# A change to a kernel

A Trainium2 kernel in raw Bass. Each change is traced through the code before it is run; then its result is given, and at the end why.

## The inputs

From the reference program:

~~~python
D_MODEL = 2048
BATCH = 1
SEQ = 128
DEPTH = 2
DEC_BATCH = 1
DEC_SEQ = 128
PAST_LEN = 128
GRID_W = 64
N_MIXERS = 2
N_HEADS = 16
HEAD_DIM = D_MODEL // N_HEADS
NA_ROWS_MAX = 8
NA_COLS = 16
RPB_R = 2 * NA_ROWS_MAX - 1
RPB_C = 2 * NA_COLS - 1
S5_CH = 16
S5_GROUPS = D_MODEL // S5_CH
S5_P = 64
Q_BLOCK = 128
EPS = 1e-6
DT_MIN = 0.001
DT_MAX = 0.1
kernel_name = "hybrid_na_s5_prefix_denoise_step"
_drawn_inputs = setup_inputs
def setup_inputs(seed: int = 0) -> dict:
    key = jax.random.key(seed)
    ks = jax.random.split(key, 32)
    f32 = jnp.float32
    d = D_MODEL
    sd = d ** -0.5
    def nrm(k, shape, s=1.0):
        return jax.random.normal(k, shape, f32) * s
    n_idx = jnp.arange(S5_P, dtype=f32)
    return {
        "x_prompt": nrm(ks[0], (BATCH, SEQ, d)),
        "x_sample": nrm(ks[1], (DEC_BATCH, DEC_SEQ, d)),
        "cache_l0_k": nrm(ks[2], (DEC_BATCH, PAST_LEN, N_HEADS, HEAD_DIM)),
        "cache_l0_v": nrm(ks[3], (DEC_BATCH, PAST_LEN, N_HEADS, HEAD_DIM)),
        "state_l1_s5": nrm(ks[4], (DEC_BATCH, 2, 2, S5_GROUPS, S5_P), 0.5),
        "c": nrm(ks[5], (DEC_BATCH, d)),
        "c_ctx": nrm(ks[6], (d,)),
        "l0_norm_g": 1.0 + nrm(ks[7], (d,), 0.1),
        "l0_w_ada": nrm(ks[8], (d, 3 * d), 0.5 * sd),
        "l0_b_ada": nrm(ks[9], (3 * d,), 0.01),
        "l0_w_in": nrm(ks[10], (d, 4 * d), sd),
        "l0_rpb": nrm(ks[11], (N_HEADS, RPB_R, RPB_C), 0.1),
        "l0_w_out": nrm(ks[12], (d, d), sd),
        "l1_norm_g": 1.0 + nrm(ks[13], (d,), 0.1),
        "l1_w_ada": nrm(ks[14], (d, 3 * d), 0.5 * sd),
        "l1_b_ada": nrm(ks[15], (3 * d,), 0.01),
        "l1_w_in": nrm(ks[16], (d, 2 * d), sd),
        "l1_a_re": -0.5 + nrm(ks[17], (2, S5_GROUPS, S5_P), 0.01),
        "l1_a_im": jnp.pi * n_idx + nrm(ks[18], (2, S5_GROUPS, S5_P), 0.01),
        "l1_log_dt": jax.random.uniform(ks[19], (2, S5_GROUPS), f32,
                                        minval=math.log(DT_MIN), maxval=math.log(DT_MAX)),
        "l1_b_re": nrm(ks[20], (2, S5_GROUPS, S5_P, S5_CH), (2.0 * S5_CH) ** -0.5),
        "l1_b_im": nrm(ks[21], (2, S5_GROUPS, S5_P, S5_CH), (2.0 * S5_CH) ** -0.5),
        "l1_c_re": nrm(ks[22], (2, S5_GROUPS, S5_CH, S5_P), (2.0 * S5_P) ** -0.5),
        "l1_c_im": nrm(ks[23], (2, S5_GROUPS, S5_CH, S5_P), (2.0 * S5_P) ** -0.5),
        "l1_d": nrm(ks[24], (d,)),
        "l1_w_glu": nrm(ks[25], (d, d), sd),
        "l1_b_glu": nrm(ks[26], (d,), 0.01),
        "l1_w_out": nrm(ks[27], (d, d), sd),
        "final_norm_g": 1.0 + nrm(ks[28], (d,), 0.1),
    }
def setup_inputs(seed=0):
    import zlib
    import numpy as np
    out = dict(_drawn_inputs(seed))
    spreads = {}
    factors = {'cache_l0_k': 2.937,
     'l0_b_ada': 4.257,
     'l0_rpb': 64.0,
     'l1_b_ada': 3.047,
     'l1_a_re': 20.615,
     'l1_b_glu': 64.0,
     'l1_c_re': 3.219,
     'l1_c_im': 3.234}
    for name, (base, spread) in spreads.items():
        noise = np.random.default_rng([zlib.crc32(name.encode()), seed]).standard_normal(out[name].shape)
        drawn = base * np.exp(spread * noise) if base else spread * noise
        out[name] = __import__('jax').numpy.asarray(drawn.astype(out[name].dtype))
    for name, factor in factors.items():
        out[name] = (out[name] * factor).astype(out[name].dtype)
    return out
~~~

## The kernel

This version passes the check below. Parts that the changes do not touch are left out, as marked.

~~~python
import math
from contextlib import ExitStack
import concourse.bass as bass
from concourse import mybir
import numpy as np
F32 = mybir.dt.float32
F32R = mybir.dt.float32r
ALU = mybir.AluOpType
ACT = mybir.ActivationFunctionType
AX = mybir.AxisListType.X
P = 128
D = 2048
# ... lines 13 to 16 left out
NCK = KT // CK
# ... lines 18 to 33 left out
B_IN0, B_OUT0, B_IN1, B_GLU, B_OUT1, B_END = 0, 16, 20, 28, 32, 36
A_EARLY = 8
UB = 2 * NCK
NU = B_END * UB
AHEAD = 3
TG = KT // 2
STAGES = (B_IN0, B_OUT0, B_IN1, B_GLU, B_OUT1)
def table_units(n):
    if n < 12:
        steps = ((1, 3, 4, 7, 8), (11, 14, 15, 17, 18), (18, 21, 22, 27, 28))[n % 3] if n else (4, 6, 7, 9, 10)
        return tuple(UB * 4 * (n // 3) + u for u in steps)
    steps = ((2, 5, 6, 8, 9), (9, 11, 12, 14, 15), (16, 18, 19, 21, 22), (23, 25, 26, 28, 29))[n - 12]
    return tuple(UB * B_OUT0 + u for u in steps)
# ... lines 47 to 49 left out
def ada_beside(b):
    if 0 <= b < 12:
        return 8 + b
    if B_OUT0 <= b < B_OUT0 + 4:
        return 20 + b - B_OUT0
    return None
S5_BESIDE = (("u", 0, UB * 22 + 1, 2), ("S", 0, UB * 22 + 3, 9), ("u", 1, UB * 23 + 4, 2), ("S", 1, UB * 23 + 6, 9),
             ("u", 2, UB * 25 + 2, 2))
SCAN_FROM = (UB * 23 + 4, UB * 24 + 7)
# ... lines 59 to 65 left out
def fin_bank(b):
    return 4 if b == B_IN1 else 7
def ada_order(b):
    return sum(ada_beside(x) is not None for x in range(b))
def build(nc, d):
    with ExitStack() as ctx:
# ... lines 72 to 151 left out
        ps = ctx.enter_context(nc.psum_tensor("ps", [P, 8, BN], F32))
# ... lines 153 to 169 left out
        s_tp, s_taff, s_xhi, s_xlo = sem("t_pe"), sem("t_affine"), sem("x_hi"), sem("x_lo")
        s_dve, s_pool = sem("dve_order"), sem("pool_order")
# ... lines 172 to 181 left out
        s_pT, s_pTsb, s_pv, s_og = sem("pT_pe"), sem("pT_sb"), sem("pv"), sem("gated_o")
# ... lines 183 to 198 left out
        s_vec, s_gsig, s_g = sem("vectors_in"), sem("glu_sig"), sem("gated_y")
# ... lines 200 to 203 left out
        def wait_evacuated(eng, b):
            if b < B_OUT0:
                eng.wait_ge(s_evA, NS * (b + 1))
            elif b < B_IN1:
                eng.wait_ge(s_evV, NS * (b - B_OUT0 + 1))
            elif b < B_GLU:
                eng.wait_ge(s_evA, NS * (B_OUT0 + b - B_IN1 + 1))
            else:
                eng.wait_ge(s_evV, NS * (B_IN1 - B_OUT0 + b - B_GLU + 1))
# ... lines 213 to 220 left out
        def _(sp):
# ... lines 222 to 242 left out
            def load_tables():
# ... lines 244 to 251 left out
                sp.wait_ge(s_wused, UB * B_GLU - 4)
# ... lines 253 to 262 left out
            for g in range(B_END * NCK):
                b, c = g // NCK, g % NCK
                if g in (84, 85, 98, 100):
                    half_b_table((84, 85, 98, 100).index(g))
                if g == B_GLU * NCK:
                    load_tables()
                    sp.wait_ge(s_S, NR * NW)
                if g == B_GLU * NCK + 2:
# ... lines 271 to 289 left out
        def _(pool):
# ... lines 291 to 375 left out
            pool.wait_ge(s_og, 8)
# ... lines 377 to 404 left out
            def store_u(w):
                wait_evacuated(pool, B_IN1 + w)
# ... lines 407 to 433 left out
            pool.wait_ge(s_wused, UB * B_GLU)
# ... lines 435 to 458 left out
        def _(pe):
# ... lines 460 to 467 left out
                for i in range(4):
                    last = mm(out[:, 2 * i:2 * i + 2], adasb[:, a % 2, i * P:(i + 1) * P], sel2[:],
                              start=True, stop=True)
                return last
            pe.wait_ge(s_const, 16 * 7)
            pe.wait_ge(s_cond, 1)
            def ada_early(a):
                if a >= 2:
                    pe.wait_ge(s_adasb, a - 1)
                for c in range(NCK):
                    pe.wait_ge(s_raw[c], 16 * (a + 1))
                    last = ada_chunk(4 if a % 2 == 0 else 1, raw[:, c], c)
                    last.then_inc(s_ada0, 1)
            def tables(k):
                for n in range(NQ):
                    units = table_units(n)
                    for half in range(2):
                        if k == units[1] + half:
                            if half == 0:
                                pe.wait_ge(s_btm, 2 * (n + 1))
                                pe.wait_ge(s_xlo, TG * (1 + n // 12))
                                if n >= 3:
                                    pe.wait_ge(s_og, 2 * min(n // 3, 4))
                                if n < 12 and n % 3 == 1:
                                    pe.wait_ge(s_qTsb, 2 * (n // 3 + 1))
                                if n < 12 and n % 3 == 2:
                                    pe.wait_ge(s_kTsb, 2 * (n // 3 + 1))
                                if n >= 1:
                                    pe.wait_ge(s_bandd, n)
                            for r in range(2):
                                for ri in range(2):
                                    c0 = (2 * r + ri) * P
                                    src = bt[:, ri, 4 * half + 2 * r:4 * half + 2 * r + 2].rearrange("p e c -> p (e c)")
                                    last = tr(ps[:, 5 + half, c0:c0 + P], src, ident[:])
                            last.then_inc(s_btT, 1)
                    if k == units[3]:
                        pe.wait_ge(s_ctm, 2 * (n + 1))
                        pe.wait_ge(s_ends, n + 1)
                        pe.wait_ge(s_bs, 2 * n + 1)
                        if n < 12 and n % 3 == 2:
                            pe.wait_ge(s_sub, 3 * (n // 3 + 1))
                        for half in range(2):
                            for ri in range(2):
                                for j in range(4):
                                    lhs = (bbf, bbb)[half][:, ri, 2 * j:2 * j + 2].rearrange("p e c -> p (e c)")
                                    j0 = (0, 2)[half]
                                    rhs = ce[:, ri, j0:j0 + CH].rearrange("p s (j e) c -> p e s j c", e=2)[:, :, :, j]
                                    out = ps[32 * j:32 * j + 32, 5, half * P:(half + 1) * P]
                                    last = mm(out.rearrange("p (e s c) -> p e s c", e=2, c=S5C), lhs, rhs,
                                              start=ri == 0, stop=ri == 1)
                        last.then_inc(s_band, 1)
            for a in range(A_EARLY):
                ada_early(a)
                pe.wait_ge(s_adasb, a + 1)
                last = ada_columns(a, ps[:, 0, 8 * a:8 * a + 8])
            last.then_inc(s_adaE, 1)
            pe.wait_ge(s_adaEout, 1)
            def transposed(i, g):
                n = TG * i + g
# ... lines 527 to 534 stand in the diff
                    for st in range(NS):
                        last = tr(ps[:, 5 + n % 3, (2 * k + st) * P:(2 * k + st + 1) * P],
                                  src[:, st, (2 * g + k) * P:(2 * g + k + 1) * P], ident[:])
                last.then_inc(s_tp, 1)
            def unit(b, u):
                k0 = UB * b + u
                if b in STAGES:
                    pe.wait_ge(s_xlo, TG * STAGES.index(b) + u + 1)
                if u == 0 and b >= 2:
                    wait_evacuated(pe, b - 2)
                pe.wait_ge(s_lo, k0 + 1)
                s = k0 % 4
                for k in range(2):
                    kt = 2 * u + k
                    for st in range(NS):
                        acc = ps[:, 2 * (b % 2) + st]
                        mm(acc, xhi[:, kt, st], whi[:, s, k], start=kt == 0, stop=False)
                        mm(acc, xhi[:, kt, st], wlo[:, k0 // 2 % 4, k0 % 2, k], start=False, stop=False)
                        last = mm(acc, xlo[:, kt, st], whi[:, s, k], start=False, stop=kt == KT - 1)
                last.then_inc(s_wused, 1)
            def q_or_k(src, dst_bank, s):
                for st in range(NS):
                    for h in range(HB):
                        last = tr(ps[:, dst_bank + st, h * P:(h + 1) * P], src[:, st, h * P:(h + 1) * P], ident[:])
                last.then_inc(s, 1)
            def attention(hb, b, u):
                j = b % 4
                if (j, u) == (1, 3):
                    wait_evacuated(pe, 4 * hb)
                    pe.wait_ge(s_bandd, 3 * hb + 1)
                    pe.wait_ge(s_bs, 2 * (3 * hb + 1))
                    if hb >= 1:
                        pe.wait_ge(s_og, 2 * hb)
                    q_or_k(qkvz[:, 0], 5, s_qT)
                if (j, u) == (2, 3):
                    wait_evacuated(pe, 4 * hb + 1)
                    pe.wait_ge(s_qTsb, 2 * (hb + 1))
                    pe.wait_ge(s_bandd, 3 * hb + 2)
                    pe.wait_ge(s_bs, 2 * (3 * hb + 2))
                    q_or_k(qkvz[:, 1], 5, s_kT)
                if (j, u) == (2, 7):
                    pe.wait_ge(s_kTsb, 2 * (hb + 1))
                    pe.wait_ge(s_bs, 2 * (3 * hb + 3))
                    pe.wait_ge(s_attin, 48 * (hb + 1))
                    pe.wait_ge(s_adaout, fins(b))
                    for h in range(HB):
                        c = slice(h * P, (h + 1) * P)
                        mm(ps[:, 5, c], qT[:, 0, c], kT[:, 0, c], start=True, stop=True)
                        mm(ps[:, 6, c], qT[:, 1, c], kT[:, 1, c], start=True, stop=True)
                        last = mm(ps[:, 7, c], qT[:, 1, c], kc_b[:, c], start=True, stop=True)
                    last.then_inc(s_sc, 1)
                if (j, u) == (3, 6):
                    pe.wait_ge(s_prob, 3 * (hb + 1))
                    pe.wait_ge(s_bandd, 3 * hb + 3)
                    pe.wait_ge(s_adaout, fins(b))
                    for i in range(3):
                        for h in range(HB):
                            c = slice(h * P, (h + 1) * P)
                            last = tr(ps[:, 5 + i, c], pr[:, i, c], ident[:])
# ... lines 594 to 603 left out
            def modulation(b, u):
                a0 = ada_beside(b - 1)
                a1 = ada_beside(b)
                if a0 is not None and u == 2:
# ... lines 608 to 610 left out
                    if b % 4 == 3 and b < B_OUT0:
                        pe.wait_ge(s_sub, 3 * (b // 4 + 1))
                    elif 4 <= b < B_OUT0:
# ... lines 614 to 636 left out
                    pe.wait_ge(s_uTsb, 2 * (n - 1))
                for v in range(4):
                    src = u2p[:, 4 * (i // 2) + v]
                    out = ps[:, 5 + n % 2, v * P:(v + 1) * P]
                    if i % 2 == 0:
                        last = tr(out, src, ident[:])
                    else:
                        last = mm(out, src, perm[:], start=True, stop=True)
                last.then_inc(s_uT, 1)
            def s5_sums(w, j):
                if j == 0:
                    pe.wait_ge(s_uTsb, 8 * (w + 1))
                    if w == 0:
                        pe.wait_ge(s_adaout, fins(B_END))
                    if w >= 2:
                        pe.wait_ge(s_bt[w - 2], 16)
                for r in (2 * j, 2 * j + 1) if j < NR // 2 else ():
                    n = NR // 2 * w + j
                    if n >= 2 and r % 2 == 0:
                        pe.wait_ge(s_Ssb, n - 1)
                    if w < 2:
                        h = 2 * w + r // 8
                        if r % 8 == 0:
                            pe.wait_ge(s_bth[h % 2], 16 * (w + 1))
                        table = bth[:, h % 2, r % 8]
                    else:
                        table = (btab2, btab3)[w - 2][:, r]
                    for dr, src in ((0, utf(w)[:, r]), (1, utr[:, r])):
                        out = ps[:, (4, 7)[n % 2], r % 2 * 2 * P:(r % 2 + 1) * 2 * P].rearrange("p (i c) -> p i c", i=2)[
                            :, :, dr * S5P:(dr + 1) * S5P]
                        last = mm(out, src, table[:, :, dr * S5P:(dr + 1) * S5P], start=True, stop=True)
                    last.then_inc(s_S, 1)
                if j >= 1:
                    n = NR // 2 * w + j - 1
                    pe.wait_ge(s_Ssb, n + 1)
                    if n >= 2:
                        pe.wait_ge(s_STsb, n - 1)
                    for k in range(2):
                        for ri in range(2):
                            c0 = (2 * ri + k) * P
                            last = tr(ps[:, 5 + n % 2, c0:c0 + P], ss[:, k, ri * P:(ri + 1) * P], ident[:])
                    last.then_inc(s_ST, 1)
            def s5_outputs(w):
                pe.wait_ge(s_hy, 2 * (w + 1))
                pe.wait_ge(s_hyf, 2 * (w + 1))
                pe.wait_ge(s_ct[w % 2], 16 * (w // 2 + 1))
                pe.wait_ge(s_kd[w % 2], 16 * 8 * (w // 2 + 1))
                for q in range(4):
                    n = 4 * w + q
                    if n >= 2:
                        pe.wait_ge(s_ysb, n - 1)
                    for k in range(4):
                        r = 4 * q + k
                        out = ps[:, 2 + n % 2, k * P:(k + 1) * P]
                        mm(out, utf(w)[:, r], kd[:, w % 2, r], start=True, stop=False)
                        for ri in range(2):
                            last = mm(out.rearrange("p (e t c) -> p e t c", e=2, c=S5C),
                                      hy[:, w % 2, ri, 4 * r:4 * r + 4].rearrange("p x j -> p (x j)"),
                                      (ctab0, ctab1)[w % 2][:, q, ri].rearrange("p t (j e) c -> p e t j c", e=2)[:, :, :, k],
# ... lines 696 to 703 stand in the diff
                if b == B_GLU:
                    wait_evacuated(pe, B_GLU - 1)
                    for j in range(NR // 2 + 1):
                        s5_sums(2, j)
                    for i in range(4):
                        s5_transposed(3, i)
                    for j in range(NR // 2 + 1):
                        s5_sums(3, j)
                    for w in range(NW):
                        s5_outputs(w)
                    pe.wait_ge(s_scan, NW)
                    pe.wait_ge(s_Ssb, NR // 2 * NW)
                    for ri in range(2):
                        last = tr(ps[:, 4, ri * P:(ri + 1) * P], fs[:, ri], ident[:])
# ... lines 718 to 725 stand in the diff
                for u in range(UB):
                    if b in STAGES and u + AHEAD < TG:
                        transposed(STAGES.index(b), u + AHEAD)
                    unit(b, u)
                    if b < B_OUT0:
                        attention(b // 4, b, u)
                    tables(UB * b + u)
                    modulation(b, u)
                    step, w, i = s5_beside(UB * b + u)
                    if step == "u":
                        s5_transposed(w, 2 * i)
                        s5_transposed(w, 2 * i + 1)
                    elif step == "S":
                        s5_sums(w, i)
        @block.scalar
        def _(act):
            af = nc.scalar.activation
            act.wait_ge(s_const, 16 * 7)
            act.wait_ge(s_cz, 1)
            af(cT32[:, :, 0:NS], condT[:], ACT.Silu).then_inc(s_cond, 1)
            def square_sums(src, c, junk, before):
                for st in range(NS):
                    if before + st > 0:
                        act.wait_ge(s_stat, before + st)
                    af(junk(st), src[:, st, c * BN:(c + 1) * BN], ACT.Square,
                       accum_out=stat[:, 24 + NS * c + st:25 + NS * c + st]).then_inc(s_stat, 1)
            def junk_bank(st):
                return ps[:, 2]
            def junk_wa(st):
                return WA[:, st, 0:BN]
            def scale_rows(i, src, dst):
                act.wait_ge(s_rstd, 2 * i + 1)
                af(stat[:, 8 * i + 4:8 * i + 6], stat[:, 8 * i + 2:8 * i + 4], ACT.Sqrt).then_inc(s_stat, 1)
                act.wait_ge(s_rstd, 2 * i + 2)
                for c in range(NCK):
                    cols = slice(c * BN, (c + 1) * BN)
                    for st in range(NS):
                        last = af(dst[:, st, cols], src[:, st, cols], ACT.Copy, scale=stat[:, 8 * i + 6 + st:8 * i + 7 + st])
                    last.then_inc(s_xn, 1)
            act.wait_ge(s_pole, 16 * 3)
            af(tmp[:, 3], tmp[:, 0], ACT.Exp).then_inc(s_exp, 1)
            act.wait_ge(s_ang, 1)
            af(tmp[:, 5], tmp[:, 4], ACT.Exp)
            af(tmp[:, 9], tmp[:, 8], ACT.Sin)
            af(tmp[:, 10], tmp[:, 8], ACT.Sin, scale=0.5).then_inc(s_mag, 1)
            def adasb_early(a):
                act.wait_ge(s_ada0, NCK * (a + 1))
                af(adasb[:, a % 2], ps[:, 4 if a % 2 == 0 else 1], ACT.Copy).then_inc(s_adasb, 1)
            def tables(k):
                for n in range(NQ):
                    units = table_units(n)
                    for half in range(2):
                        if k == units[1] + half:
                            if n >= 1:
                                act.wait_ge(s_bsout[half], 16 * n)
                            act.wait_ge(s_btT, 2 * n + half + 1)
                            af(bs[:, half].rearrange("p x c -> p (x c)"), ps[:, 5 + half], ACT.Copy).then_inc(s_bs, 1)
                            c0 = (n % 4 * 2 + half) * BN
                            act.wait_ge(s_bs, 2 * n + half + 1)
# ... lines 785 to 809 left out
            def high(i, g):
                n = TG * i + g
                act.wait_ge(s_tp, n + 1)
                done = TG // 2 * (i // 2) + g // 2 + 1
                if i in (0, 2) and g % 2 == 0:
                    act.wait_ge(s_taff, done)
                elif i in (0, 2):
                    if g == 1:
                        act.wait_ge(s_adaEout, 1)
                        if i == 2:
                            act.wait_ge(s_adaout, fins(B_OUT0))
                    for k in range(2):
                        for st in range(NS):
                            kt = 2 * g + k
                            x = ps[:, 5 + n % 3, (2 * k + st) * P:(2 * k + st + 1) * P]
                            last = af(x, x, ACT.Identity, bias=shT[:, i // 2, kt, st:st + 1],
                                      scale=gsT[:, i // 2, kt, st:st + 1])
                    last.then_inc(s_tact, 1)
                    act.wait_ge(s_tact, done)
                af(xhi[:, 2 * g:2 * g + 2].rearrange("p k s c -> p (k s c)"), ps[:, 5 + n % 3], ACT.Copy).then_inc(s_xhi, 1)
            def evacuate_in0(b):
                hb, j = b // 4, b % 4
                if hb >= 1:
# ... lines 833 to 840 left out
                    else:
                        act.wait_ge(s_og, 2 * hb)
# ... lines 843 to 881 left out
                    if n >= 1:
                        act.wait_ge(s_ST, n)
                    af(ss[:].rearrange("p r c -> p (r c)"), ps[:, (4, 7)[n % 2]], ACT.Copy).then_inc(s_Ssb, 1)
                if j == 1 and w == 0:
                    act.wait_ge(s_kept, 32)
                    act.wait_ge(s_xn, 8)
                if j == 1 and w >= 2:
                    act.wait_ge(s_hy, 2 * (w - 1))
                    act.wait_ge(s_hyf, 2 * (w - 1))
                if j >= 1:
                    n = NR // 2 * w + j - 1
                    act.wait_ge(s_ST, n + 1)
                    dst = sb[:, w % 2, :, :, 8 * (j - 1):8 * j].rearrange("p k i x -> p i x k")
                    af(dst, ps[:, 5 + n % 2].rearrange("p (i x k) -> p i x k", i=2, k=NCH), ACT.Copy).then_inc(s_STsb, 1)
            def s5_backward(w):
                act.wait_ge(s_scan, w + 1)
                act.wait_ge(s_wused, UB * B_GLU)
                if w >= 2:
                    act.wait_ge(s_y, 4 * (w - 1))
                src = sb[:, w % 2].rearrange("p k i x -> p i x k")
                for ri in range(2):
                    dst = hy[S5P:P, w % 2, ri]
                    af(dst[:, :, NCH - 1], h0[S5P:P, w, ri], ACT.Copy)
                    af(dst[:, :, 0:NCH - 1], src[S5P:P, ri, :, 0:NCH - 1][:, :, ::-1], ACT.Copy).then_inc(s_hy, 1)
            def s5_outputs(w):
                if w >= 2:
                    act.wait_ge(s_yout[w - 2], 32)
                for q in range(4):
                    n = 4 * w + q
                    act.wait_ge(s_y, n + 1)
                    for e in range(2):
                        h = slice(e * M2, (e + 1) * M2)
                        src_y = ps[h, 2 + n % 2].rearrange("p (r e t c) -> p e t r c", r=4, e=2, t=CH)[:, e]
                        dst = ys[h, w % 2, :, 64 * q:64 * q + 64].rearrange("p t (r c) -> p t r c", r=4)
                        last = af(dst, src_y, ACT.Gelu_apprx_tanh)
                    last.then_inc(s_ysb, 1)
                act.wait_ge(s_ysb, 4 * (w + 1))
                for e in range(2):
                    c0 = w * BN + e * 256
                    act.dma_start(y_d[:, c0:c0 + 256].rearrange("(m t) c -> m t c", t=CH),
                                  ys[e * M2:(e + 1) * M2, w % 2]).then_inc(s_yout[w], 16)
            for k in range(-4, NU):
                if k + 4 < NU and not 0 <= k + 4 - UB * B_GLU < 4:
                    split(k + 4)
                b, u = k // UB, k % UB
                if b in STAGES and u + AHEAD < TG:
                    high(STAGES.index(b), u + AHEAD)
                if k >= 0 and u == 0 and ada_beside(b - 1) is not None:
                    a = ada_beside(b - 1)
                    act.wait_ge(s_ada1, NCK * ada_order(b))
                    if ada_order(b) > 2:
                        act.wait_ge(s_adafin, fins(b - 1))
                    af(adasb[:, a % 2], ps[:, 4], ACT.Copy).then_inc(s_adasb, 1)
                if 0 <= b < B_OUT0:
                    attention(b // 4, b % 4, u)
                tables(k)
                step, w, i = s5_beside(k)
                if step == "u":
                    s5_transposed(w, 2 * i)
# ... lines 941 to 946 stand in the diff
                    if 0 <= b < B_OUT0:
                        evacuate_in0(b)
                    if B_IN1 <= b < B_IN1 + NW:
                        w = b - B_IN1
                        if w >= 2:
                            act.wait_ge(s_ubout[w % 2], 32 * (w // 2))
                        for st in range(NS):
                            af(ub[:, w % 2, st], ps[:, 2 * (b % 2) + st], ACT.Copy).then_inc(s_evA, 1)
                    if b == B_IN1 + NW:
                        for i in range(2):
                            act.wait_ge(s_ubout[i], 32 * NW // 2)
                    if B_IN1 + NW <= b < B_GLU:
                        c0 = (b - B_IN1 - NW) * BN
                        for st in range(NS):
                            af(WA[:, st, c0:c0 + BN], ps[:, 2 * (b % 2) + st], ACT.Silu).then_inc(s_evA, 1)
                    if B_OUT0 <= b < B_IN1 or b >= B_OUT1:
                        n = b - B_OUT0 if b < B_IN1 else 4 + b - B_OUT1
                        act.wait_ge(s_x2, n + 1)
                        square_sums(X, b % 4, junk_wa, 9 * (1 + n // 4) + NS * (n % 4))
                    if b == B_IN1 - 1:
                        act.wait_ge(s_stat, 17)
                        scale_rows(1, X, WA)
                    if b == B_GLU - 1:
                        s5_backward(0)
                        for j in range(NR // 2 + 1):
                            s5_sums(2, j)
                        for i in range(4):
                            s5_transposed(3, i)
                        s5_backward(1)
                        for j in range(NR // 2 + 1):
                            s5_sums(3, j)
                        s5_outputs(0)
                        s5_outputs(1)
                        for w in (2, 3):
                            s5_backward(w)
                            s5_outputs(w)
                        act.wait_ge(s_fsT, 1)
                        af(fso[:].rearrange("p i c -> p (i c)"), ps[:, 4, 0:2 * P], ACT.Copy).then_inc(s_fso, 1)
                        for j in range(4):
                            split(UB * B_GLU + j)
                    if B_GLU <= b < B_OUT1:
                        for st in range(NS):
                            n = NS * (b - B_GLU) + st
                            act.wait_ge(s_evV, NS * (B_IN1 - B_OUT0) + n + 1)
# ... lines 991 to 997 stand in the diff
            scale_rows(2, X, WA)
        @block.vector
        def _(dve):
            seq = chain(dve, s_dve)
            tt = nc.vector.tensor_tensor
            ts = nc.vector.tensor_scalar
            nc.vector.memset(cT32[:], 0.0).then_inc(s_cz, 1)
            nc.vector.memset(apw[:, 0, 0], 1.0)
            seq(nc.vector.memset(apw[:, 1, 0], 0.0))
            ldt, are, aim, dt, xr, mag, th, kk, rr, sn, sh_, t0, t1, t2, f_re, f_im, den = [tmp[:, i] for i in range(17)]
            dve.wait_ge(s_exp, 1)
            tt(xr, are, dt, ALU.mult)
            seq(tt(th, aim, dt, ALU.mult))
            seq(ts(kk, th, 1.0 / (2 * math.pi), ROUND, ALU.mult, ALU.add))
            seq(ts(kk, kk, -ROUND, None, ALU.add))
            seq(nc.vector.scalar_tensor_tensor(rr, kk, -TWO_PI_HI, th, ALU.mult, ALU.add))
            seq(nc.vector.scalar_tensor_tensor(rr, kk, -TWO_PI_LO, rr, ALU.mult, ALU.add))
            ts(rr, rr, 3.1415925, -3.1415925, ALU.min, ALU.max).then_inc(s_ang, 1)
            def mean_squares(i):
                ss_, ms, root, inv = (stat[:, 8 * i + j:8 * i + j + 2] for j in (0, 2, 4, 6))
                dve.wait_ge(s_stat, 9 * i + 8)
                seq(nc.vector.tensor_reduce(ss_, stat[:, 24:32].rearrange("p (c s) -> p s c", s=NS), AX, ALU.add))
                ts(ms, ss_, 1.0 / D, EPS, ALU.mult, ALU.add).then_inc(s_rstd, 1)
                dve.wait_ge(s_stat, 9 * i + 9)
                nc.vector.reciprocal(inv, root).then_inc(s_rstd, 1)
            dve.wait_ge(s_mag, 1)
            seq(tt(t0, sh_, sh_, ALU.mult))
            seq(ts(t0, t0, -2.0, 1.0, ALU.mult, ALU.add))
            tt(apw[:, 0, 1], mag, t0, ALU.mult)
            seq(tt(apw[:, 1, 1], mag, sn, ALU.mult))
            for i, j in ((1, 1), (2, 1), (2, 2)):
                tt(t0, apw[:, 0, i], apw[:, 0, j], ALU.mult)
                tt(t1, apw[:, 1, i], apw[:, 1, j], ALU.mult)
                tt(t2, apw[:, 0, i], apw[:, 1, j], ALU.mult)
                seq(tt(den, apw[:, 1, i], apw[:, 0, j], ALU.mult))
                tt(apw[:, 0, i + j], t0, t1, ALU.subtract)
                last = tt(apw[:, 1, i + j], t2, den, ALU.add)
                if i + j < CH:
                    seq(last)
            last.then_inc(s_pow, 1)
            dve.wait_ge(s_pow, 1)
            tt(t0, are, are, ALU.mult)
            seq(tt(t1, aim, aim, ALU.mult))
            seq(tt(den, t0, t1, ALU.add))
            seq(nc.vector.reciprocal(den, den))
            seq(ts(t2, apw[:, 0, 1], -1.0, None, ALU.add))
            tt(f_re, t2, are, ALU.mult)
            seq(tt(t0, apw[:, 1, 1], aim, ALU.mult))
            seq(tt(f_re, f_re, t0, ALU.add))
            tt(ff[:, 0], f_re, den, ALU.mult)
            tt(f_im, apw[:, 1, 1], are, ALU.mult)
            seq(tt(t0, t2, aim, ALU.mult))
            seq(tt(f_im, f_im, t0, ALU.subtract))
            tt(ff[:, 1], f_im, den, ALU.mult).then_inc(s_f, 1)
            dve.wait_ge(s_f, 1)
            mean_squares(0)
            def b_table(n):
                dve.wait_ge(s_parb, 16 * (n + 1))
                dve.wait_ge(s_pwb, n + 1)
# ... lines 1057 to 1151 left out
            def low(i, g):
                n = TG * i + g
                dve.wait_ge(s_xhi, n + 1)
                tt(xlo[:, 2 * g:2 * g + 2].rearrange("p k s c -> p (k s c)"), ps[:, 5 + n % 3],
                   xhi[:, 2 * g:2 * g + 2].rearrange("p k s c -> p (k s c)").bitcast(F32), ALU.subtract).then_inc(s_xlo, 1)
# ... lines 1157 to 1160 left out
            def attention(hb, j, u):
# ... lines 1162 to 1181 left out
                if (j, u) == (3, 7):
                    dve.wait_ge(s_pv, hb + 1)
                    wait_evacuated(dve, 4 * hb + 3)
                    if hb >= 1:
                        dve.wait_ge(s_og, 2 * hb)
                    for st in range(NS):
                        seq(tt(by_head(tmo[:, st]), by_head(ps[:, 5 + st]), over_keys(asm[:, 8 + st]), ALU.mult))
                        tt(WA[:, st, hb * BN:(hb + 1) * BN], tmo[:, st], qkvz[:, 3, st], ALU.mult).then_inc(s_og, 1)
# ... lines 1190 to 1205 left out
            def residual(b, lay, buf):
                c0 = b % 4 * BN
                dve.wait_ge(s_wused, UB * (b + 1))
                for st in range(NS):
                    tt(buf[:, st], ps[:, 2 * (b % 2) + st], gate[:, st, c0:c0 + BN], ALU.mult).then_inc(s_evV, 1)
                wait_evacuated(dve, b)
                for st in range(NS):
                    last = tt(X[:, st, c0:c0 + BN], X[:, st, c0:c0 + BN], buf[:, st], ALU.add)
                last.then_inc(s_x2, 1)
                dve.wait_ge(s_x2, b % 4 + 1 + 4 * lay)
            def scan(*steps):
                chains = []
                for i, (w, k) in enumerate(steps):
                    if k == 0:
                        dve.wait_ge(s_STsb, 8 * (w + 1))
                        if w == 0:
                            dve.wait_ge(s_h0, 16)
                            dve.wait_ge(s_factors, 1)
                    now = h0[:, w].rearrange("p i x -> p i x") if k == 0 else sb[:, w % 2, k - 1]
                    last = tt((t12, t12b)[w % 2][:], coef[:, w], now.unsqueeze(2).to_broadcast([P, 2, 2, 2 * GW]), ALU.mult)
                    chains.append((sb[:, w % 2, k], (t12, t12b)[w % 2]))
                seq(last)
                for half in range(2):
                    for nxt, t in chains:
                        last = tt(nxt, nxt, t[:, half], ALU.add)
                    seq(last)
            def scanned(w):
                fin = sb[:, w % 2, NCH - 1].rearrange("p i (r e s) -> p i e r s", e=2, s=NS)
                for e in range(2):
                    g0 = w * GW + e * NR
                    last = nc.vector.tensor_copy(fs[:, :, g0:g0 + NR], fin[:, :, e, :, 0])
                last.then_inc(s_scan, 1)
            def s5_forward(w):
                dve.wait_ge(s_scan, w + 1)
                dve.wait_ge(s_wused, UB * B_GLU)
                if w >= 2:
                    dve.wait_ge(s_y, 4 * (w - 1))
                src = sb[:, w % 2].rearrange("p k i x -> p i x k")
                for ri in range(2):
                    dst = hy[0:S5P, w % 2, ri]
                    nc.vector.tensor_copy(dst[:, :, 0], h0[0:S5P, w, ri])
                    nc.vector.tensor_copy(dst[:, :, 1:NCH], src[0:S5P, ri, :, 0:NCH - 1]).then_inc(s_hyf, 1)
            for k in range(-4, NU):
                if k + 4 < NU and not 0 <= k + 4 - UB * B_GLU < 4:
                    split(k + 4)
                b, u = k // UB, k % UB
                if b in STAGES and u + AHEAD < TG:
                    i = STAGES.index(b)
                    if i in (0, 2) and (u + AHEAD) % 2 == 0:
                        modulated(i, u + AHEAD)
                    low(i, u + AHEAD)
                if k >= 0:
                    modulation(b, u)
                due = [(w, k - SCAN_FROM[w]) for w in range(2) if 0 <= k - SCAN_FROM[w] < NCH and k < UB * B_GLU]
                if due:
                    scan(*due)
                    if due[0] == (0, NCH - 1):
                        scanned(0)
                if k == UB * B_GLU:
                    wait_evacuated(dve, B_GLU - 1)
                    for w in range(NW):
                        dve.wait_ge(s_yin[w], 16)
                    for st in range(NS):
# ... lines 1269 to 1274 stand in the diff
                if u == UB - 1:
                    if B_OUT0 <= b < B_IN1:
                        if b == B_OUT0:
                            dve.wait_ge(s_x2in, 32)
                        residual(b, 0, pr)
                    if b == B_IN1 - 1:
                        mean_squares(1)
                    if b == B_GLU - 1:
                        s5_forward(0)
                        for c in range(k + 1 - SCAN_FROM[1], NCH):
                            scan((1, c))
                        scanned(1)
                        s5_forward(1)
                        for c in range(NCH + SCAN_LAG):
                            scan(*(([(2, c)] if c < NCH else []) + ([(3, c - SCAN_LAG)] if c >= SCAN_LAG else [])))
                            if c == NCH - 1:
                                scanned(2)
                                s5_forward(2)
                        scanned(3)
                        s5_forward(3)
                        for j in range(4):
                            split(UB * B_GLU + j)
                    if B_GLU <= b < B_OUT1:
                        c0 = (b - B_GLU) * BN
                        dve.wait_ge(s_wused, UB * (b + 1))
                        dve.wait_ge(s_vec, 32)
                        for st in range(NS):
                            n = NS * (b - B_GLU) + st
# ... lines 1303 to 1308 stand in the diff
                            g_ = WA[:, st, c0:c0 + BN]
                            tt(g_, g_, tg[:, 2 + st], ALU.mult).then_inc(s_g, 1)
                    if b == B_OUT1:
# ... lines 1312 to 1318 stand in the diff
                                modulated(i, g)
                        for g in range(AHEAD):
                            low(i, g)
            mean_squares(2)
            for c in range(NCK):
                cols = slice(c * BN, (c + 1) * BN)
                dve.wait_ge(s_xn, 8 + c + 1)
                for st in range(NS):
                    last = tt(X[:, st, cols], WA[:, st, cols], gfin[:, cols], ALU.mult)
                last.then_inc(s_fin, 1)
_OUTS = {"y": (NS, P, D), "new_k": (P, D), "new_v": (P, D), "new_state": (2, 2, S5G, S5P)}
def _blocks(w):
    n = w.shape[1] // BN
    v = w.reshape(NCK, CK, P, n, BN).transpose(3, 2, 0, 1, 4)
    return v.reshape(n, P, NCK, CK * BN)
def _quarters(a):
    v = a.reshape(P, NW, 2, 4, 4, -1).transpose(0, 1, 3, 4, 2, 5)
    return v.reshape(a.shape)
def _lay_out(i):
    f = np.float32
    w_in0 = _blocks(i["l0_w_in"]).reshape(4, 4, P, NCK, CK * BN).transpose(1, 0, 2, 3, 4).reshape(16, P, NCK, CK * BN)
    out = {
        "x": np.stack([i["x_prompt"][0], i["x_sample"][0]]),
        "w": np.concatenate([w_in0, _blocks(i["l0_w_out"]), _blocks(i["l1_w_in"]), _blocks(i["l1_w_glu"]),
                             _blocks(i["l1_w_out"])]),
        "wada": np.concatenate([_blocks(i["l0_w_ada"]), _blocks(i["l1_w_ada"])]),
        "condT": np.stack([i["c_ctx"], i["c"][0]]).reshape(NS, KT, P).transpose(2, 1, 0),
        "gT": np.stack([i["l0_norm_g"], i["l1_norm_g"]]).reshape(2, KT, P).transpose(2, 0, 1),
        "bT": np.stack([i["l0_b_ada"], i["l1_b_ada"]]).reshape(24, 4, P).transpose(2, 0, 1),
        "bgate": np.concatenate([i["l0_b_ada"][2 * D:], i["l1_b_ada"][2 * D:]]).reshape(8, BN),
        "b_glu": i["l1_b_glu"],
        "g_fin": i["final_norm_g"],
        "ident": np.eye(P, dtype=f),
        "kcT": i["cache_l0_k"][0].reshape(P, 4, HB, P).transpose(1, 3, 2, 0).reshape(4, P, BN),
        "vc": i["cache_l0_v"][0].reshape(P, 4, BN).transpose(1, 0, 2),
        "are": _quarters(i["l1_a_re"].transpose(0, 2, 1).reshape(P, S5G)),
        "aim": _quarters(i["l1_a_im"].transpose(0, 2, 1).reshape(P, S5G)),
        "ldt": _quarters(np.repeat(i["l1_log_dt"][:, None], S5P, axis=1).reshape(P, S5G)),
        "par": np.stack([_quarters(a.reshape(P, S5G, S5C)).reshape(P, NQ, GQ, S5C) for a in (
            i["l1_b_re"].transpose(0, 2, 1, 3), i["l1_b_im"].transpose(0, 2, 1, 3),
            i["l1_c_re"].transpose(0, 3, 1, 2), i["l1_c_im"].transpose(0, 3, 1, 2))]).transpose(2, 1, 0, 3, 4),
    }
    rows = np.arange(P)
    perm = np.zeros((P, P), f)
    perm[rows, rows // NCH * NCH + NCH - 1 - rows % NCH] = 1.0
    out["perm"] = perm
    sel2 = np.zeros((P, NS), f)
    sel2[rows[rows % 32 < NS], rows[rows % 32 < NS] % 32] = 1.0
    out["sel2"] = sel2
    out["selbc"] = np.repeat(sel2[:, :, None], P, axis=2)
    q, k = rows[:, None], rows[None, :]
    dr = k // GRID_W - q // GRID_W + NA_ROWS - 1
    dc = np.clip(k % GRID_W - q % GRID_W + NA_COLS - 1, 0, 2 * NA_COLS - 2)
    c0 = np.clip(q % GRID_W - NA_COLS // 2, 0, GRID_W - NA_COLS)
    ok = (k % GRID_W >= c0) & (k % GRID_W < c0 + NA_COLS)
    bias = np.where(ok[None], i["l0_rpb"][:, dr, dc], f(NEG))
    out["bias"] = bias.reshape(4, HB, P, P).transpose(0, 2, 1, 3).reshape(4, P, BN)
    skip = i["l1_d"].reshape(NW, 2, 4, 4, S5C)
    dm = np.zeros((4, 2, S5C, NW, 4, 2, S5C), f)
# ... lines 1378 to 1400 left out
~~~

## The check

Each version is built for the chip and then run in the instruction-level simulator with its race detector on. The run must end, and the outputs must be finite and agree with the reference within bounds. A version can fail by a data race, a semaphore race, a deadlock, NaN or inf, wrong values, a read of memory that it has not written, or a refusal by the build. The simulator fills memory that was never written with NaN and refuses most reads of bytes that still belong to an earlier tile.

## Change 1, to the kernel above

~~~diff
--- before.py
+++ after.py
@@ -527,8 +527,12 @@
                 src = (WA, WA, WA, Y, WA)[i]
                 if i in (0, 2):
                     pe.wait_ge(s_xn, 4 * (i // 2) + g // 2 + 1)
+                if i == 1:
+                    pe.wait_ge(s_og, 2 * (g // 2 + 1))
                 if i == 3:
                     pe.wait_ge(s_yin[g // 2], 16)
+                if i == 4:
+                    pe.wait_ge(s_g, 2 * (g // 2 + 1))
                 if g >= AHEAD:
                     pe.wait_ge(s_xlo, n - AHEAD + 1)
                 for k in range(2):
@@ -696,8 +700,6 @@
                                       start=False, stop=ri == 1)
                     last.then_inc(s_y, 1)
             for b in range(B_END):
-                if b == B_OUT0:
-                    pe.wait_ge(s_og, 8)
                 if b == B_IN1:
                     pe.wait_ge(s_bandd, NQ)
                     pe.wait_ge(s_bs, 2 * NQ)
@@ -718,8 +720,6 @@
                     last.then_inc(s_fsT, 1)
                     pe.wait_ge(s_STsb, 8 * NW)
                     pe.wait_ge(s_ysb, 4 * NW)
-                if b == B_OUT1:
-                    pe.wait_ge(s_g, 8)
                 if b in STAGES:
                     for g in range(AHEAD):
                         transposed(STAGES.index(b), g)
@@ -941,6 +941,9 @@
                     s5_transposed(w, 2 * i + 1)
                 elif step == "S":
                     s5_sums(w, i)
+                if k + 1 in (UB * B_OUT0, UB * B_OUT1):
+                    for g in range(AHEAD):
+                        high(STAGES.index(b + 1), g)
                 if u == UB - 1:
                     if 0 <= b < B_GLU and not B_OUT0 <= b < B_IN1:
                         act.wait_ge(s_wused, UB * (b + 1))
@@ -991,7 +994,7 @@
                             if n >= 2:
                                 act.wait_ge(s_g, n - 1)
                             af(tg[:, 2 + st], tg[:, st], ACT.Sigmoid).then_inc(s_gsig, 1)
-                    if b + 1 in STAGES:
+                    if b + 1 in (B_IN0, B_IN1, B_GLU):
                         for g in range(AHEAD):
                             high(STAGES.index(b + 1), g)
             act.wait_ge(s_stat, 26)
@@ -1269,6 +1272,9 @@
                         last = tt(WA[:, st], WA[:, st], Y[:, st], ALU.mult)
                     last.then_inc(s_yz, 1)
                     dve.wait_ge(s_yz, 1)
+                if k + 1 == UB * B_OUT0:
+                    for g in range(AHEAD):
+                        low(1, g)
                 if 0 <= b < B_OUT0:
                     attention(b // 4, b % 4, u)
                 tables(k)
@@ -1303,6 +1309,9 @@
                             if n >= 2:
                                 dve.wait_ge(s_gsig, n - 1)
                             tt(tg[:, st], ps[:, 2 * (b % 2) + st], bglu[:, c0:c0 + BN], ALU.add).then_inc(s_evV, 1)
+                        if k + 1 == UB * B_OUT1:
+                            for g in range(AHEAD):
+                                low(4, g)
                         for st in range(NS):
                             n = NS * (b - B_GLU) + st
                             dve.wait_ge(s_gsig, n + 1)
@@ -1312,7 +1321,7 @@
                         dve.wait_ge(s_back, 32)
                     if b >= B_OUT1:
                         residual(b, 1, tg)
-                    if b + 1 in STAGES:
+                    if b + 1 in (B_IN0, B_IN1, B_GLU):
                         i = STAGES.index(b + 1)
                         if i in (0, 2):
                             for g in range(0, AHEAD, 2):
~~~

### Trace

1. The hunks in order.
 - PE `transposed`: adds `s_og >= 2*(g//2+1)` for i=1 and `s_g >= 2*(g//2+1)` for i=4. It reads WA and writes bank `5 + n % 3`.
 - PE stage loop: drops `s_og >= 8` at b=16.
 - PE stage loop: drops `s_g >= 8` at b=32.
 - ACT: `high(1, 0..2)` and `high(4, 0..2)` move to k=127 and k=255, ahead of the `u == UB - 1` block. They read banks 5-7 and write xhi.
 - ACT: the old site keeps only stages 0, 20 and 28.
 - DVE: `low(1, 0..2)` moves to k=127, ahead of `attention(3, 3, 7)`. It reads banks 5-7 and xhi, and writes xlo.
 - DVE: `low(4, 0..2)` moves between the `evV` adds and the `s_gsig` waits of b=31.
 - DVE: the old site keeps stages 0, 20 and 28.

2. Do the new `s_og` thresholds cover the WA columns read? `transposed(1, g)` reads columns (2g)·128 to (2g+2)·128. For g=0 and 1 these are 0..511, written by head block 0, whose two increments make `s_og` 2. For g=2, columns 512..767 belong to block 1, threshold 4. For g=6, columns 1536..1791 belong to block 3, threshold 8. The line `tt(WA[:, st, hb * BN:(hb + 1) * BN], ...).then_inc(s_og, 1)` closes this for WA. The DVE writer is one serial queue, so a count of 2(hb+1) names exactly these writes.

3. The removed wait also stood before PSUM writes, so the banks need numbers. TG is 8 (2048/128 = 16 tiles, halved), so for i=1 n = 8+g. Banks: n=8 gives 5+2=7, n=9 gives 5, n=10 gives 6, n=11 gives 7, n=12 gives 5, n=13 gives 6.

4. Who still needs banks 5 and 6 at the end of b=15? DVE at (j,u)=(3,7) does `dve.wait_ge(s_pv, hb + 1)` and then `tt(by_head(tmo[:, st]), by_head(ps[:, 5 + st]), ...)`. So bank 5 (st=0) and bank 6 (st=1) hold the attention output of head block 3 until those reads. The PE lines that issue PV are left out, but the PE calls `attention` only while `b < B_OUT0`, so PV lies before the stage-16 transposes in PE order.

5. Does anything printed hold PE `transposed(1, 1)` back until the read of bank 5? Its waits are `s_og >= 2*(1//2+1)` = 2, met since head block 0, and no `s_xlo` wait because g < AHEAD. Nothing printed at b=16 before the call waits for that read. So n=9 writes bank 5 and n=10 (threshold 4, block 1) writes bank 6 while `s_og` may be 6.

6. The DVE order makes it worse. At k=127 the new `low(1, g)` for g=0..2 stands before `attention(b // 4, b % 4, u)`. `low(1, 1)` waits `s_xhi >= 10`, ACT `high(1, 1)` waits `s_tp >= 10`, and the PE raises `s_tp` to 10 after writing bank 5. The same chain with 11 covers bank 6. Hence both transposes must land before DVE reads PV: block 3 of the gated output is built from transposed WA data. That overwrite is ordered, so by itself it gives finite wrong values on every schedule, not a race.

7. Is there an unordered pair as well? After `transposed(1, 3)` (n=11, bank 7), `unit(16, 0)` waits `s_xlo >= 9`, evacuation of b=14 and `s_lo >= 129`. None needs DVE `attention(3, 3, 7)`: split(128) is issued at k=124. `tables(128)` has no PE step, since the n=12 units begin at 130. Modulation's visible work starts at u=2; its other lines are left out. At u=1 `transposed(1, 4)` has n=12, bank 5, waits `s_og >= 6` and `s_xlo >= 12-3+1 = 10`. Count 10 comes from `low(1, 1)`, and 6 from block 2. The DVE read of bank 5 comes after `low(1, 2)` and increments `s_og` to 7 only afterwards. Neither order of the PE write and that DVE read is enforced.

8. The same at u=2: `transposed(1, 5)` has n=13, bank 6, waits `s_og >= 6` and `s_xlo >= 11`, the last from `low(1, 2)`. The DVE read of bank 6, st=1, follows that. Only g=6 asks for 8. This is TensorE writing a bank that VectorE reads; the Trainium skill's PSUM page says the hardware does not arbitrate such a pair but raises a collision and can return wrong data, so a semaphore is needed per bank and quadrant.

9. Could the moves deadlock instead? ACT `high` at k=127 waits for `s_tp` 9..11. PE reaches those after b=15, needing evacuation of b=13 for its units, not of b=15. DVE (3,7) waits evacuation of 15, which ACT issues after `high`. PE first needs `s_og` 8 at g=6, u=3. No cycle appears in the printed lines; attention lines are left out, so where pT is copied cannot be checked fully.

10. xhi reuse: `high(1, 0)` now precedes the `s_wused >= 128` wait and overwrites xhi tiles that `unit(15, 7)`'s era read. It waits `s_tp >= 9`, incremented by a PE instruction after all of b=15's matmuls. The skill's TensorE page has MATMULs complete in program order, which closes it; xlo follows through `s_xhi`.

11. Stage 32: n=32, 33, 34 take banks 7, 5, 6. The printed GLU code for b=28..31 uses accumulators in banks 0-3, and DVE reads `ps[:, 2 * (b % 2) + st]`; stage 28's own `high` and `low` read banks 5-7, but `unit(28, 7)` waits `s_xlo >= 32`, so no reader is left in 5-7 for n=32, 33, 34. `transposed(4, g)` needs `s_g` 2, 2, 4, available before b=31's gating. ACT's `high` before the last sigmoid, and DVE's `low` after its adds, wait only on the PE, which does not need `s_g` 8 until g=6. The columns match: block c is complete at `s_g` 2(c+1). This part holds.

12. Weighing: stage 32 looks sound, stage 16 is not. Two faults share one cause, the loss of `s_og >= 8` as guard of banks 5 and 6. The n=9 and n=10 transposes destroy PV in an ordered way, which would show at the output comparison. The n=12 and n=13 writes against the DVE reads have no ordering path, and the race detector meets those during the run, before outputs are compared. The forecast is a PSUM data race, with wrong values next in line.

Verdict before the run: it fails with a data race (chance of passing: 3 in 100).

### Result

The version failed with a data race.

~~~text
PsumBankConflict: PSUM bank conflict (core 0): DVE READ(ps) and the earlier PE WRITE(ps) both use PSUM bank 5, partitions 0-31, and nothing orders them: the earlier instruction is PE instruction #2488 and engine DVE is only synchronized with PE instructions through #2468.
Prior Instruction I-4391 :  PE Matmult out=[dt.float32@ps_set+2944:[[4096, 128], [1, 128]]] in=[dt.float32@ident_58_set:[[128, 128], [1, 128]], dt.float32@WA_57_set+3200:[[4096, 128], [1, 128]]] start_tensor_calc=True stop_tensor_calc=True is_transpose=True tile_size=(128, 128) tile_position=(0, 0)  update:S[t_pe]++1
Current Instruction I-10500 : DVE TensorTensor wait:S[gated_o]>=6 out=[dt.float32@tmo_82_set:[[1024, 128], [1, 512]]] in=[dt.float32@ps_set+2560:[[4096, 128], [1, 512]], dt.float32@asm_81_set+32:[[64, 128], [1, 4], [0, 128]]] op=AluOpType.mult  update:S[dve_order]++1
~~~

## Trying a fix

Step 7 found it: PE #2488 is the last transpose of `transposed(1, 4)` into bank 5 (2944 = 5·512+384, WA 3200 = 2048+9·128); I-10500 is the `(3, 7)` read. Steps 5 and 6 hold too: banks 5 and 6 need `s_og` 8, `low` after attention.

~~~diff
--- before.py
+++ after.py
@@ -529,5 +529,5 @@
                     pe.wait_ge(s_xn, 4 * (i // 2) + g // 2 + 1)
                 if i == 1:
-                    pe.wait_ge(s_og, 2 * (g // 2 + 1))
+                    pe.wait_ge(s_og, 8 if g >= 1 else 2)
                 if i == 3:
                     pe.wait_ge(s_yin[g // 2], 16)
@@ -943,5 +943,5 @@
                     s5_sums(w, i)
                 if k + 1 in (UB * B_OUT0, UB * B_OUT1):
-                    for g in range(AHEAD):
+                    for g in range(1 if k + 1 == UB * B_OUT0 else AHEAD):
                         high(STAGES.index(b + 1), g)
                 if u == UB - 1:
@@ -995,6 +995,6 @@
                                 act.wait_ge(s_g, n - 1)
                             af(tg[:, 2 + st], tg[:, st], ACT.Sigmoid).then_inc(s_gsig, 1)
-                    if b + 1 in (B_IN0, B_IN1, B_GLU):
-                        for g in range(AHEAD):
+                    if b + 1 in (B_IN0, B_OUT0, B_IN1, B_GLU):
+                        for g in range(1 if b + 1 == B_OUT0 else 0, AHEAD):
                             high(STAGES.index(b + 1), g)
             act.wait_ge(s_stat, 26)
@@ -1274,6 +1274,5 @@
                     dve.wait_ge(s_yz, 1)
                 if k + 1 == UB * B_OUT0:
-                    for g in range(AHEAD):
-                        low(1, g)
+                    low(1, 0)
                 if 0 <= b < B_OUT0:
                     attention(b // 4, b % 4, u)
@@ -1322,10 +1321,10 @@
                     if b >= B_OUT1:
                         residual(b, 1, tg)
-                    if b + 1 in (B_IN0, B_IN1, B_GLU):
+                    if b + 1 in (B_IN0, B_OUT0, B_IN1, B_GLU):
                         i = STAGES.index(b + 1)
                         if i in (0, 2):
                             for g in range(0, AHEAD, 2):
                                 modulated(i, g)
-                        for g in range(AHEAD):
+                        for g in range(1 if i == 1 else 0, AHEAD):
                             low(i, g)
             mean_squares(2)
~~~

Only n=8, in bank 7, now runs before the gated output is done; n=9 and everything later on the PE wait for `s_og` 8. ACT evacuates b=15 before `high(1, 1)`, and DVE finishes attention before `low(1, 1)`, so the new wait closes no cycle. The counts keep their order. Bank 7's last attention readers stand in left-out lines, likely ahead of PV. Stage 32 stays early, and a fault hidden there is the other risk. Chance of passing: 90 in 100.

The patched version passed the check.

In the simulator the run confirms that, with the waits of 8, no conflict is left and nothing deadlocks; the patched version was not run on a chip. It cures the race and the overwrite, and gives up the early `high` and `low` for g=1 and g=2 of stage 16. "banks 5 and 6 need `s_og` 8" is false for bank 5: count 7 already follows its read. That bank 7 is free rests on left-out lines, as the forecast said.

## Why change 1 failed

In the original kernel `pe.wait_ge(s_og, 8)` guarded banks 5 and 6 as well as WA. The rule comes from the message and the Trainium skill's PSUM page: accesses by two engines to one bank and quadrant need ordering. Change 1 let `transposed(1, 4)` write bank 5 on `s_og >= 6` and `s_xlo >= 10`, and neither follows the DVE read of that bank in `attention(3, 3, 7)`. A chip would meet this fault: a collision can give wrong reads, and `transposed(1, 1)` overwrites PV in bank 5 before its read by construction (output effect not run).

The trace in hindsight. Step 7 decided it. Step 6's ordered overwrite by n=9 and n=10 follows from the code, but no output was compared in the failing run; the patched version lacks it, as it lacks the bank 6 pair of step 8.

Step 11 is false where it says `high` and `low` "wait only on the PE": `low` waits `s_xhi`, which ACT increments. No cycle results, since ACT's `high` waits only `s_tp` there. Step 8's "Only g=6 asks for 8" is also inexact: 2·(7//2+1) is 8, so g=7 asks for it too; g=6 is the first to do so, and the race is unaffected.

The patched version keeps the early stage-32 moves, which bears out step 11's conclusion, in the simulator only. Steps 4, 7 and 9 rested partly on left-out PV, modulation and attention lines.

To carry over. When one full-count wait is split into per-column waits, list every buffer the old wait protected, including the PSUM banks the consumer writes as scratch, and check each new threshold against the last reader of those banks.
